# A change to a kernel

A Trainium2 kernel in Tile for eight cores. Each change is traced through the code before it is run; then its result is given, and at the end why.

## The inputs

From the reference program:

~~~python
D_MODEL = 2048
BATCH = 1
SEQ = 256
DEPTH = 1
HEAD_DIM = 64
MIX_WIDTH = D_MODEL
A_WIDTH = MIX_WIDTH // 2
B_WIDTH = MIX_WIDTH - A_WIDTH
A_HEADS = A_WIDTH // HEAD_DIM
B_Q_HEADS = B_WIDTH // HEAD_DIM
B_KV_HEADS = max(1, B_Q_HEADS // 8)
B_GROUP = B_Q_HEADS // B_KV_HEADS
KV_B_WIDTH = B_KV_HEADS * HEAD_DIM
QKV_WIDTH = 3 * A_WIDTH + B_WIDTH + 2 * KV_B_WIDTH
DILATED_PATTERNS = ((128, 1), (512, 4), (2048, 16))
SWA_WINDOW = 128
BLOCK = 128
D_FF = ((8 * D_MODEL // 3 + 255) // 256) * 256
PLE_DIM = 256
ALIBI_MAX_BIAS = 8.0
EPS = 1e-6
kernel_name = 'hybrid_dilated_swa_macaron_layer'
_drawn_inputs = setup_float32
def setup_float32(seed: int = 0) -> dict:
    key = jax.random.key(0)
    keys = jax.random.split(key, 32)
    ctr = [0]
    def nk():
        ctr[0] += 1
        return keys[ctr[0] - 1]
    def w(shape, fan_in):
        return jax.random.normal(nk(), (DEPTH,) + shape, jnp.float32) * (fan_in ** -0.5)
    def gain(n):
        return 1.0 + 0.05 * jax.random.normal(nk(), (DEPTH, n), jnp.float32)
    def small(shape, scale):
        return scale * jax.random.normal(nk(), (DEPTH,) + shape, jnp.float32)
    return {
        'x': jax.random.normal(nk(), (BATCH, SEQ, D_MODEL), jnp.float32),
        'p': jax.random.normal(nk(), (DEPTH, BATCH, SEQ, PLE_DIM), jnp.float32),
        'g_ffn1_pre': gain(D_MODEL),
        'w_ffn1_gate': w((D_MODEL, D_FF), D_MODEL),
        'w_ffn1_up': w((D_MODEL, D_FF), D_MODEL),
        'w_ffn1_down': w((D_FF, D_MODEL), D_FF),
        'g_ffn1_post': gain(D_MODEL),
        'g_mix_pre': gain(D_MODEL),
        'w_qkv': w((D_MODEL, QKV_WIDTH), D_MODEL),
        'b_qkv': small((QKV_WIDTH,), 0.02),
        'attn_sinks': small((B_KV_HEADS, B_GROUP), 1.0),
        'g_out_a': gain(A_WIDTH),
        'g_out_b': gain(B_WIDTH),
        'w_o': w((MIX_WIDTH, D_MODEL), MIX_WIDTH),
        'b_o': small((D_MODEL,), 0.02),
        'g_mix_post': gain(D_MODEL),
        'g_ffn2_pre': gain(D_MODEL),
        'w_ffn2_gate': w((D_MODEL, D_FF), D_MODEL),
        'w_ffn2_up': w((D_MODEL, D_FF), D_MODEL),
        'w_ffn2_down': w((D_FF, D_MODEL), D_FF),
        'g_ffn2_post': gain(D_MODEL),
        'g_ple_pre': gain(D_MODEL),
        'w_ple_gate': w((D_MODEL, D_MODEL), D_MODEL),
        'w_ple_proj': w((PLE_DIM, D_MODEL), PLE_DIM),
        'g_ple_post': gain(D_MODEL),
    }
def setup_float32(seed=0):
    import zlib
    import numpy as np
    out = dict(_drawn_inputs(seed))
    spreads = {}
    factors = {'g_out_b': 2.67,
     'b_o': 4.583,
     'g_ffn2_pre': 2.939,
     'g_ffn2_post': 4.181,
     'g_ple_pre': 17.917,
     'g_out_a': 3.781,
     'g_ple_post': 3.139}
    for name, (base, spread) in spreads.items():
        noise = np.random.default_rng([zlib.crc32(name.encode()), seed]).standard_normal(out[name].shape)
        drawn = base * np.exp(spread * noise) if base else spread * noise
        out[name] = jnp.asarray(drawn.astype(out[name].dtype))
    for name, factor in factors.items():
        out[name] = (out[name] * factor).astype(out[name].dtype)
    return out
def setup_inputs():
    return {k: jnp.asarray(v).astype(jnp.bfloat16) for k, v in setup_float32(0).items()}
~~~

## The kernel

This version passes the check below.

~~~python
import numpy as np
import concourse.bass as bass
from concourse import mybir
BF = mybir.dt.bfloat16
F32 = mybir.dt.float32
F32R = mybir.dt.float32r
I32 = mybir.dt.int32
ALU = mybir.AluOpType
ACT = mybir.ActivationFunctionType
AX = mybir.AxisListType
ALL = ("core_a", "core_b", "hbm")
GROUP = [list(range(8))]
D = 2048
EPS = 1e-6
MAGIC = float(0x5F3759DF)
def input_shard_spec():
    col3 = (None, None, ALL)
    own = (None, ALL)
    return {
        "w_ffn1_gate": col3, "w_ffn1_up": col3, "w_ffn1_down": col3,
        "w_ffn2_gate": col3, "w_ffn2_up": col3, "w_ffn2_down": col3,
        "w_o": col3, "w_ple_gate": col3, "w_ple_proj": col3,
        "g_ffn1_post": own, "g_mix_pre": own, "g_mix_post": own, "b_o": own,
        "g_ffn2_pre": own, "g_ffn2_post": own, "g_ple_pre": own, "g_ple_post": own,
        "g_out_a": own, "g_out_b": own,
        "attn_sinks": (None, "core_a", ("core_b", "hbm")),
    }
def tables():
    q = np.arange(128)[:, None]
    k = np.arange(128)[None, :]
    dist = np.stack([128 + q - k, q - k], axis=1)
    count = ((dist >= 0) & (dist <= 128)).astype(np.float64)
    count += (dist >= 0) & (dist % 4 == 0)
    count += (dist >= 0) & (dist % 16 == 0)
    log_a = np.where(count > 0, np.log(np.maximum(count, 1)), -1e30)
    mask_b = np.where((dist >= 0) & (dist <= 127), 0.0, -1e30)
    sub = -np.stack([log_a, mask_b], axis=1)
    c = np.arange(8)
    slopes = np.stack([2.0 ** -(c + 0.25), 2.0 ** -(c + 0.75), 2.0 ** -(c + 0.5), 2.0 ** -(c + 1.0)], axis=1)
    both = np.concatenate([dist.reshape(128, 256), sub.reshape(128, 512)], axis=1)
    return both.astype(np.float32), slopes.astype(np.float32), np.eye(128, dtype=np.float32)
class Stream:
    def __init__(self, gen, prio):
        self.gen, self.prio, self.ready, self.light = gen, prio, 0.0, False
def weave(streams):
    now = 0.0
    live = list(streams)
    cur = live[0]
    while live:
        able = [s for s in live if s.ready <= now]
        if not able:
            now = min(s.ready for s in live)
            continue
        light = [s for s in able if s.light]
        if light:
            run = min(light, key=lambda s: s.prio)
        else:
            if cur not in able:
                cur = min(able, key=lambda s: s.prio)
            run = cur
        try:
            busy, lat, at, run.light = step(next(run.gen))
        except StopIteration:
            live.remove(run)
            continue
        now += busy
        run.ready = max(now + lat, at)
def step(t):
    busy, lat, at, light = tuple(t) + (0.0, False)[len(t) - 2:]
    return busy, lat, at, light
MM = 0.0665
def kernel(tc, ins, outs):
    E = mybir.EngineType
    with tc.manual_schedule(engines={E.PE, E.DVE, E.Activation, E.Pool, E.SP}):
        build(tc, ins, outs)
def build(tc, ins, outs):
    nc = tc.nc
    V, S, PE, SP, GP = nc.vector, nc.scalar, nc.tensor, nc.sync, nc.gpsimd
    both_np, slopes_np, eye_np = tables()
    t_both = nc.inline_tensor(both_np, name="t_both")
    t_slopes = nc.inline_tensor(slopes_np, name="t_slopes")
    t_eye = nc.inline_tensor(eye_np, name="t_eye")
    with tc.sbuf_pool(name="main", bufs=1) as mp, tc.sbuf_pool(name="work", bufs=2) as wp, \
            tc.sbuf_pool(name="big", bufs=1) as bp, tc.psum_pool(name="ps", bufs=8) as pp:
        def psum(dtype=F32):
            return pp.tile([128, 512 if dtype != BF else 1024], dtype, tag="ps", name="ps")
        recent = []
        def load(out, in_, depth):
            ins_ = SP.dma_start(out=out, in_=in_)
            if len(recent) >= depth:
                tc.add_manual_dep(ins_.ins, recent[-depth].ins.name,
                                  mybir.DependencyInfo(mybir.DependencyClass.Sync, mybir.DependencyReason.DATA), reason="few loads in flight")
            recent.append(ins_)
        NEAR, FAR = 4, 3
        x_sb = mp.tile([128, 2, D], BF, tag="x_sb", name="x_sb")
        for hf in range(2):
            load(x_sb[:, hf, :], ins["x"][0, hf * 128:(hf + 1) * 128, :], 8)
        eye = mp.tile([128, 128], F32, name="eye")
        S.dma_start(out=eye[:], in_=t_eye[:, :])
        rows = mp.tile([16, 128], BF, name="rows")
        S.dma_start(out=rows[:], in_=ins["g_ffn1_pre"][0:1, :].rearrange("o (c p) -> (o c) p", p=128))
        pid_gp = GP.partition_id()
        GAINS = ("g_ffn1_post", "g_mix_pre", "g_mix_post", "b_o", "g_ffn2_pre", "g_ffn2_post", "g_ple_pre", "g_ple_post")
        wide = mp.tile([1, 8, 256], BF, name="wide")
        for i, name in enumerate(GAINS):
            S.dma_start(out=wide[0:1, i, :], in_=ins[name][0:1, :])
        NROW = 7
        rows2 = mp.tile([NROW, 128], BF, name="rows2")
        col_of = {}
        at = 0
        for name in ("g_out_a", "g_out_b"):
            S.dma_start(out=rows2[at:at + 1, :], in_=ins[name][0:1, :])
            col_of[name] = at
            at += 1
        sink_bf = mp.tile([128, 2], BF, name="sink_bf")
        S.dma_start(out=sink_bf[:], in_=ins["attn_sinks"][0, 0:1, :].to_broadcast([128, 2]))
        bq = ins["b_qkv"]
        for name, off in (("b_qa", 0), ("b_ka", 1024), ("b_va", 2048), ("b_qb", 3072)):
            GP.dma_start(out=rows2[at:at + 1, :], in_=bq[0:1, bass.ds(pid_gp * 128 + off, 128)])
            col_of[name] = at
            at += 1
        GP.dma_start(out=rows2[at:at + 1, 0:64], in_=bq[0:1, bass.ds((pid_gp // 4) * 64 + 4096, 64)])
        GP.dma_start(out=rows2[at:at + 1, 64:128], in_=bq[0:1, bass.ds((pid_gp // 4) * 64 + 4224, 64)])
        col_of["b_kvb"] = at
        slope = mp.tile([128, 4], F32, name="slope")
        GP.dma_start(out=slope[:], in_=t_slopes[bass.ds(pid_gp, 1), :].to_broadcast([128, 4]))
        GUCOLS = ((0, 256), (256, 448))
        def load_gu(n, depth):
            tiles = []
            vg = ins[f"w_ffn{n}_gate"][0].rearrange("(c p) f -> p c f", p=128)
            vu = ins[f"w_ffn{n}_up"][0].rearrange("(c p) f -> p c f", p=128)
            for g, (c0, w) in enumerate(GUCOLS):
                parts = []
                for k in range(4):
                    t = mp.tile([128, 4, 2, w], BF, tag=f"gu{g}_{k}", name=f"gu{n}_{g}_{k}")
                    load(t[:, :, 0, :], vg[:, 4 * k:4 * k + 4, c0:c0 + w], depth)
                    load(t[:, :, 1, :], vu[:, 4 * k:4 * k + 4, c0:c0 + w], depth)
                    parts.append(t)
                tiles.append(parts)
            return tiles
        def load_down(n, depth):
            v = ins[f"w_ffn{n}_down"][0].rearrange("(s r) c -> s r c", r=704)
            full = []
            for t0, nt in ((0, 2), (2, 2), (4, 1)):
                t = mp.tile([128, 8, nt, 256], BF, tag=f"wd{t0}", name=f"wd{n}_{t0}")
                for j in range(nt):
                    for sh in range(2):
                        load(t[:, 4 * sh:4 * sh + 4, j, :],
                             v[4 * sh:4 * sh + 4, (t0 + j) * 128:(t0 + j + 1) * 128, :].rearrange("s p c -> p s c"), depth)
                full.append(t)
            half = mp.tile([128, 4, 256], BF, tag="wdh", name=f"wdh{n}")
            vh = v[:, 640:704, :].rearrange("(s e) p c -> e p s c", e=2)
            load(half[0:64, :, :], vh[0], depth)
            load(half[64:128, :, :], vh[1], depth)
            return full, half
        u1_t = mp.tile([128, 4096], BF, tag="u1", name="u1")
        gu1 = load_gu(1, NEAR)
        pid_sp = SP.partition_id()
        x_own = bp.tile([128, 2, 256], BF, tag="pr1", name="x_own")
        load(x_own[:], ins["x"][0, :, bass.ds(pid_sp * 256, 256)].rearrange("(h t) c -> t h c", h=2), NEAR)
        both = bp.tile([128, 6, 128], F32, tag="sc1", name="both")
        load(both[:], t_both[:, :].rearrange("p (a k) -> p a k", k=128), NEAR)
        wd1 = load_down(1, NEAR)
        wqkv = mp.tile([128, 16, 640], BF, tag="wqkv", name="wqkv")
        vq = ins["w_qkv"][0].rearrange("(c p) f -> p c f", p=128)
        QA, KA, QB, KVB, VA = range(5)
        for i, off in ((QA, 0), (KA, 1024), (QB, 3072), (KVB, None), (VA, 2048)):
            for hk in range(2):
                ck = slice(8 * hk, 8 * hk + 8)
                if off is None:
                    load(wqkv[:, ck, i * 128:i * 128 + 64], vq[:, ck, bass.ds((pid_sp // 4) * 64 + 4096, 64)], NEAR)
                    load(wqkv[:, ck, i * 128 + 64:i * 128 + 128], vq[:, ck, bass.ds((pid_sp // 4) * 64 + 4224, 64)], NEAR)
                else:
                    load(wqkv[:, ck, i * 128:(i + 1) * 128], vq[:, ck, bass.ds(pid_sp * 128 + off, 128)], NEAR)
        wo = u1_t[:].rearrange("p (c f) -> p c f", c=16)
        p_sb = mp.tile([128, 2, 256], BF, name="p_sb")
        wpp = mp.tile([128, 2, 256], BF, name="wpp")
        later = {}
        def load_later():
            vo = ins["w_o"][0].rearrange("(c p) f -> p c f", p=128)
            for k in range(4):
                load(wo[:, 4 * k:4 * k + 4, :], vo[:, 4 * k:4 * k + 4, :], FAR)
            load(p_sb[:], ins["p"][0, 0].rearrange("(h t) c -> t h c", h=2), FAR)
            load(wpp[:], ins["w_ple_proj"][0].rearrange("(c p) f -> p c f", p=128), FAR)
            later["gu2"] = load_gu(2, FAR)
            later["wd2"] = load_down(2, FAR)
            later["wpg"] = wpg = mp.tile([128, 16, 256], BF, tag="wqkv", name="wpg")
            vp = ins["w_ple_gate"][0].rearrange("(c p) f -> p c f", p=128)
            for k in range(4):
                load(wpg[:, 4 * k:4 * k + 4, :], vp[:, 4 * k:4 * k + 4, :], FAR)
        ones_b = mp.tile([128, 512], BF, name="ones_b")
        V.memset(ones_b[:], 1.0)
        ones_r = mp.tile([128, 128], F32R, name="ones_r")
        V.memset(ones_r[:].bitcast(F32), 1.0)
        mhalf = mp.tile([128, 2], F32, name="mhalf")
        V.memset(mhalf[:], -0.5)
        eye_b = mp.tile([128, 128], BF, name="eye_b")
        V.tensor_copy(eye_b[:], eye[:])
        warm = mp.tile([128, 1], F32, name="warm")
        S.activation(warm[:], eye[:, 0:1], ACT.Exp)
        def keep_warm(n):
            pw = psum()
            for _ in range(n):
                PE.matmul(pw[:], lhsT=ones_b[:, 0:128], rhs=ones_b[:], start=True, stop=True)
        def rsqrt(ms, out):
            n = out.shape[1]
            GP.tensor_tensor(out, ms, mhalf[:, 0:n], ALU.pow)
        def bcast_rows(r, dst):
            diag = wp.tile([128, 128], F32R, name="diag")
            V.tensor_scalar(diag[:], eye[:], r, None, ALU.mult)
            yield 0.0, 0.5, 0.0, True
            pb = psum()
            PE.matmul(pb[:, 0:128], lhsT=ones_r[:], rhs=diag[:], start=True, stop=True)
            S.copy(dst, pb[:, 0:128])
        keep_warm(7)
        pre1 = mp.tile([128, 16], F32, name="pre1")
        pt = psum(BF)
        PE.transpose(pt[:, 0:16], rows[0:16, :], eye_b[0:16, 0:16])
        V.tensor_copy(pre1[:], pt[:, 0:16])
        u1 = u1_t[:].rearrange("p (h c t) -> p h c t", h=2, c=16)
        rh = [mp.tile([128, 1], F32, name=f"rh{hf}") for hf in range(2)]
        Rh = [mp.tile([128, 128], F32, name=f"Rh{hf}") for hf in range(2)]
        h2 = mp.tile([128, 2], F32, name="h2")
        bias = mp.tile([128, 4, 2, 128], F32, name="bias")
        junk = bias[:].rearrange("p h b k -> p (h b k)").bitcast(BF)
        for hf in range(2):
            for b in range(2):
                pt = psum(BF)
                ptv = pt[:].rearrange("p (c t) -> p c t", c=8)
                for j in range(8):
                    c = 8 * b + j
                    PE.transpose(ptv[:, j, :], x_sb[:, hf, c * 128:(c + 1) * 128], eye_b[:])
                V.tensor_tensor(u1[:, hf, 8 * b:8 * b + 8, :], ptv, pre1[:, 8 * b:8 * b + 8].unsqueeze(2).to_broadcast([128, 8, 128]), ALU.mult)
            S.activation(junk, x_sb[:, hf, :], ACT.Square, accum_out=h2[:, hf:hf + 1])
        def x_stats(hf):
            ms = wp.tile([128, 1], F32, name="ms")
            V.tensor_scalar(ms[:], h2[:, hf:hf + 1], 1.0 / D, EPS, ALU.mult, ALU.add)
            rsqrt(ms[:], rh[hf][:])
            yield from bcast_rows(rh[hf][:], Rh[hf][:])
        cols = mp.tile([128, NROW], F32, name="cols")
        gb = mp.tile([128, 8, 256], BF, name="gb")
        h_own = [mp.tile([128, 256], F32, name=f"h{hf}") for hf in range(2)]
        a_own = [mp.tile([128, 256], F32, name=f"a{hf}") for hf in range(2)]
        gpp = [mp.tile([128, 256], F32, name=f"gpp{k}") for k in range(3)]
        sink = mp.tile([128, 2], F32, name="sink")
        nsink = mp.tile([128, 2], F32, name="nsink")
        pT = mp.tile([128, 2, 256], BF, name="pT")
        e_sb = mp.tile([128, 2, 256], F32, name="e_sb")
        def col(name):
            c = col_of[name]
            return cols[:, c:c + 1]
        def gain(name):
            return gb[:, GAINS.index(name), :]
        def late_gains():
            pt = psum(BF)
            PE.transpose(pt[:, 0:NROW], rows2[:], eye_b[0:NROW, 0:NROW])
            V.tensor_copy(cols[:], pt[:, 0:NROW])
            for k in range(4):
                pg = psum()
                PE.matmul(pg[:], lhsT=ones_b[0:1, 0:128], rhs=wide[0:1, 2 * k:2 * k + 2, :].rearrange("o a c -> o (a c)"), start=True, stop=True)
                S.copy(gb[:, 2 * k:2 * k + 2, :], pg[:].rearrange("p (a c) -> p a c", a=2))
            for name, f in (("g_ffn1_post", 0.25), ("g_ffn2_post", 0.25), ("g_ple_post", 0.5)):
                V.tensor_scalar(gain(name), gain(name), f, None, ALU.mult)
            for k, (a, b) in enumerate((("g_ffn1_post", "g_mix_pre"), ("g_mix_post", "g_ffn2_pre"), ("g_ffn2_post", "g_ple_pre"))):
                V.tensor_tensor(gpp[k][:], gain(a), gain(b), ALU.mult)
        def late_h():
            for hf in range(2):
                V.tensor_copy(h_own[hf][:], x_own[:, hf, :])
                V.tensor_tensor(a_own[hf][:], x_own[:, hf, :], gain("g_mix_pre"), ALU.mult)
        def late_bias():
            for h in range(4):
                a = 2 + 2 * (h // 2)
                V.scalar_tensor_tensor(bias[:, h], both[:, 0:2, :], slope[:, h:h + 1], both[:, a:a + 2, :], ALU.mult, ALU.add)
            V.tensor_copy(sink[:], sink_bf[:])
            V.tensor_scalar(nsink[:], sink[:], -1.0, None, ALU.mult)
        def late_e():
            pt = psum(BF)
            ptv = pt[:, 0:512].rearrange("p (m t) -> p m t", m=2)
            for m in range(2):
                for hf in range(2):
                    PE.transpose(ptv[:, m, hf * 128:(hf + 1) * 128], p_sb[:, hf, m * 128:(m + 1) * 128], eye_b[:])
            S.copy(pT[:], ptv)
            for hf in range(2):
                pe = psum()
                for c in range(2):
                    PE.matmul(pe[:, 0:256], lhsT=pT[:, c, hf * 128:(hf + 1) * 128], rhs=wpp[:, c, :], start=(c == 0), stop=(c == 1))
                S.copy(e_sb[:, hf, :], pe[:, 0:256])
        hb = [[
            mp.tile([128, 8, 2, 128], BF, name=f"hb0_{hf}"),
            mp.tile([128, 8, 2, 128], BF, name=f"hb1_{hf}"),
            mp.tile([128, 8, 128], BF, name=f"hb2_{hf}"),
            mp.tile([128, 8, 128], BF, name=f"hb3_{hf}"),
        ] for hf in range(2)]
        ub = [mp.tile([128, 8, 2, 128], BF, name=f"ub{hf}") for hf in range(2)]
        ob = [hb[hf][0] for hf in range(2)]
        fb_all = mp.tile([128, 2, 8, 256], BF, tag="x_sb", name="fb_all")
        fb = [fb_all[:, hf] for hf in range(2)]
        sb1 = [[mp.tile([128, 8], F32, name=f"sb1_{k}_{hf}") for hf in range(2)] for k in range(3)]
        sb2 = [[mp.tile([128, 8, 2], F32, name=f"sb2_{k}_{hf}") for hf in range(2)] for k in range(3)]
        sbo = [mp.tile([128, 8, 2], F32, name=f"sbo{hf}") for hf in range(2)]
        sbp = [mp.tile([128, 8], F32, name=f"sbp{hf}") for hf in range(2)]
        shared = hb[0] + hb[1] + ub + [fb_all] + sum(sb1, []) + sum(sb2, []) + sbo + sbp
        state = {}
        def send(dst, src, pattern):
            cc = state["cc"]
            sem = state["sems"].pop(0)
            inc = cc.remote_dma_broadcast_einops(dst, src, remote_sem=sem, repeat=pattern)
            cc.wait_inc(sem, inc, acquire=[dst])
        mixes = {}
        GU_AT = ((8.2, 9.8, 11.4, 13.0), (15.7, 18.5, 21.2, 24.0))
        def mix_tail(n, gu):
            if n not in mixes:
                mixes[n] = []
                for k in range(4):
                    t = mp.tile([128, 4, 2, 64], BF, tag=f"mix{k}", name=f"mix{n}_{k}")
                    V.tensor_copy(t[:], gu[1][k][:, :, :, 384:448])
                    mixes[n].append(t)
            return mixes[n]
        def gate_up(n, gu, ucol, hf):
            R = Rh[hf]
            for g in range(3):
                if g < 2:
                    mix = None
                    regs = [(lambda c, gate=gate, i=i, g=g: gu[g][c // 4][:, c % 4, gate, i * 128:(i + 1) * 128]) for gate in range(2) for i in range(2)]
                else:
                    mix = mix_tail(n, gu)
                    regs = [(lambda c, gate=gate: gu[1][c // 4][:, c % 4, gate, 256:384]) for gate in range(2)]
                    regs.append(lambda c: mix[c // 4][:, c % 4, :, :].rearrange("p a k -> p (a k)"))
                bank = psum()
                for c in range(16):
                    if n == 1 and g < 2 and c % 4 == 0:
                        yield 0.0, 0.0, GU_AT[g][c // 4]
                    for k, w in enumerate(regs):
                        PE.matmul(bank[:, k * 128:(k + 1) * 128], lhsT=w(c), rhs=ucol(c), start=(c == 0 and k == 0), stop=(c == 15), skip_group_check=True)
                    if c % 2 and c < 15:
                        yield 2 * len(regs) * MM, 0.0
                if g == 1:
                    mix_tail(n, gu)
                if n == 1 and g == 0:
                    yield 2 * len(regs) * MM, 0.0
                    yield from x_stats(hf)
                else:
                    yield 2 * len(regs) * MM, 0.0
                if g < 2:
                    Rb = R[:].unsqueeze(1).to_broadcast([128, 2, 128])
                    bv = bank[:].rearrange("p (g i t) -> p g i t", g=2, i=2)
                    tt = wp.tile([128, 2, 128], F32, name="tt")
                    th = wp.tile([128, 2, 128], F32, name="th")
                    V.tensor_tensor(tt[:], bv[:, 0], Rb, ALU.mult)
                    S.activation(th[:], tt[:], ACT.Tanh, scale=0.5)
                    w_ = wp.tile([128, 2, 128], F32, name="w_")
                    V.tensor_tensor(w_[:], bv[:, 1], Rb, ALU.mult)
                    V.scalar_tensor_tensor(tt[:], th[:], 1.0, tt[:], ALU.add, ALU.mult)
                    src = wp.tile([128, 2, 128], BF, name="hsrc")
                    V.tensor_tensor(src[:], tt[:], w_[:], ALU.mult)
                    send(hb[hf][g][:], src[:], "R p i t -> S p R i t")
                else:
                    bv = bank[:, 0:384].rearrange("p (k t) -> p k t", k=3)
                    tt = bp.tile([128, 3, 128], F32, tag=f"tt3{hf}", name="tt3")
                    V.tensor_tensor(tt[:], bv, R[:].unsqueeze(1).to_broadcast([128, 3, 128]), ALU.mult)
                    th = wp.tile([128, 2, 128], F32, name="th")
                    S.activation(th[:, 0, :], tt[:, 0, :], ACT.Tanh, scale=0.5)
                    S.activation(th[0:64, 1, :], tt[0:64, 2, :], ACT.Tanh, scale=0.5)
                    up = wp.tile([64, 128], F32, name="uph")
                    S.copy(up[:], tt[64:128, 2, :])
                    s3 = wp.tile([128, 2, 128], F32, name="w_")
                    src = wp.tile([128, 2, 128], BF, name="hsrc")
                    V.scalar_tensor_tensor(s3[:, 0, :], th[:, 0, :], 1.0, tt[:, 0, :], ALU.add, ALU.mult)
                    V.tensor_tensor(src[:, 0, :], s3[:, 0, :], tt[:, 1, :], ALU.mult)
                    send(hb[hf][2][:], src[:, 0, :], "R p t -> S p R t")
                    V.scalar_tensor_tensor(s3[0:64, 1, :], th[0:64, 1, :], 1.0, tt[0:64, 2, :], ALU.add, ALU.mult)
                    V.tensor_tensor(src[0:64, 1, :], s3[0:64, 1, :], up[:], ALU.mult)
                    send(hb[hf][3][0:64, :, :], src[0:64, 1, :], "R p t -> S p R t")
                if n == 1 and g == 2 and hf == 0:
                    late_h()
                    late_bias()
                if n == 1 and g == 0 and hf == 1:
                    late_gains()
        def down(wd, hf, out):
            full, half = wd
            pf = psum()
            order = []
            for g in range(2):
                for s in range(8):
                    for i in range(2):
                        order.append((full[g][:, s, i, :], hb[hf][g][:, s, i, :]))
            for s in range(8):
                order.append((full[2][:, s, 0, :], hb[hf][2][:, s, :]))
            for s in range(4):
                order.append((half[:, s, :], hb[hf][3][:, 2 * s, :]))
            for k, (w, h) in enumerate(order):
                if k == 32:
                    pair = hb[hf][3][:].rearrange("p (s e) t -> p s e t", e=2)
                    V.tensor_copy(pair[64:128, :, 0, :], pair[0:64, :, 1, :])
                PE.matmul(pf[:, 0:256], lhsT=h, rhs=w, start=(k == 0), stop=(k == len(order) - 1))
                if k % 4 == 3:
                    yield 8 * MM, 0.0
            out.append(pf[:, 0:256])
        def transition(k, f, fscale, post, pre, nxt, hf):
            h, a = h_own[hf], a_own[hf]
            st = wp.tile([128, 1], F32, name="st")
            st2 = wp.tile([128, 2], F32, name="st2")
            jk = wp.tile([128, 256], BF, name="jk")
            fg = wp.tile([128, 256], F32, name="fg")
            b = wp.tile([128, 256], F32, name="b")
            S.activation(jk[:], f, ACT.Square, scale=fscale, accum_out=st[:])
            send(sb1[k][hf][:].unsqueeze(2), st[:], "R p f -> S p R f")
            V.tensor_tensor(fg[:], f, gain(post), ALU.mult)
            V.tensor_tensor(b[:], f, gpp[k][:], ALU.mult)
            S.activation(jk[:], fg[:], ACT.Square, accum_out=st2[:, 1:2])
            jk2 = wp.tile([128, 256], BF, name="jk2")
            V.tensor_tensor_reduce(jk2[:], h[:], fg[:], 2.0, 0.0, ALU.mult, ALU.add, st2[:, 0:1])
            send(sb2[k][hf][:], st2[:], "R p f -> S p R f")
            yield 0.0, 1.6, 0.0, True
            ms = wp.tile([128, 1], F32, name="ms")
            V.tensor_scalar(ms8(), sb1[k][hf][:], 1.0 / D, EPS / 8, ALU.mult, ALU.add, accum_out=ms[:])
            rf = wp.tile([128, 1], F32, name="rf")
            rsqrt(ms[:], rf[:])
            u = wp.tile([128, 256], BF, name="u")
            V.scalar_tensor_tensor(u[:], b[:], rf[:], a[:], ALU.mult, ALU.add)
            yield 0.0, 1.6, 0.0, True
            pt = psum(BF)
            for m in range(2):
                PE.transpose(pt[:, m * 128:(m + 1) * 128], u[:, m * 128:(m + 1) * 128], eye_b[:])
            uT = wp.tile([128, 2, 128], BF, name="uT")
            S.copy(uT[:], pt[:, 0:256].rearrange("p (m t) -> p m t", m=2))
            send(ub[hf][:], uT[:], "R p m t -> S p R m t")
            sm = wp.tile([128, 2], F32, name="sm")
            V.tensor_reduce(sm[:], sb2[k][hf][:].rearrange("p r f -> p f r"), AX.X, ALU.add)
            t1 = wp.tile([128, 1], F32, name="t1")
            V.scalar_tensor_tensor(t1[:], sm[:, 1:2], rf[:], sm[:, 0:1], ALU.mult, ALU.add)
            V.scalar_tensor_tensor(h[:], fg[:], rf[:], h[:], ALU.mult, ALU.add)
            V.scalar_tensor_tensor(h2[:, hf:hf + 1], t1[:], rf[:], h2[:, hf:hf + 1], ALU.mult, ALU.add)
            ms2 = wp.tile([128, 1], F32, name="ms")
            V.tensor_scalar(ms2[:], h2[:, hf:hf + 1], 1.0 / D, EPS, ALU.mult, ALU.add)
            rsqrt(ms2[:], rh[hf][:])
            if nxt is not None:
                V.tensor_tensor(a[:], h[:], gain(nxt), ALU.mult)
                yield 0.13, 1.6, 0.0, True
                yield from bcast_rows(rh[hf][:], Rh[hf][:])
                yield 0.07, 0.4
            else:
                yield 0.13, 2.5
        kaT = mp.tile([128, 256], BF, name="kaT")
        kbT = mp.tile([128, 256], BF, name="kbT")
        va = mp.tile([128, 2, 128], BF, name="va")
        vb = mp.tile([128, 2, 64], BF, name="vb")
        AT = {QA: 41.0, KA: 44.0, QB: 47.0, KVB: 50.0, VA: 53.5}
        def attention(hf, out):
            tok = slice(hf * 128, (hf + 1) * 128)
            uv = ub[hf][:].rearrange("p r m t -> p (r m) t")
            Rb = Rh[hf][:].unsqueeze(1).to_broadcast([128, 2, 128])
            nb = hf + 1
            nk = 128 * nb
            bl = bias[:, :, 2 - nb:2, :].rearrange("p h b k -> p h (b k)")
            qT = wp.tile([128, 2, 128], BF, name="qT")
            sc = bp.tile([128, 4, nk], F32, tag=f"sc{hf}", name="sc")
            pr = bp.tile([128, 4, nk], BF, tag=f"pr{hf}", name="pr")
            prT = bp.tile([128, 4, nb, 128], BF, tag=f"prT{hf}", name="prT")
            mneg = wp.tile([128, 4], F32, name="mneg")
            es = wp.tile([128, 2], F32, name="es")
            den = wp.tile([128, 4], F32, name="den")
            rden = wp.tile([128, 4], F32, name="rden")
            def proj(dst, i):
                yield 0.0, 0.0, AT[i]
                for c in range(16):
                    PE.matmul(dst, lhsT=wqkv[:, c, i * 128:(i + 1) * 128], rhs=uv[:, c, :], start=(c == 0), stop=(c == 15))
                    if c % 4 == 3:
                        yield 4 * MM, 0.0
            def scores(ab, kT):
                for j in range(2):
                    r = slice(64 * j, 64 * j + 64)
                    h = 2 * ab + j
                    ps = psum()
                    PE.matmul(ps[:, 0:nk], lhsT=qT[r, ab, :], rhs=kT[r, 0:nk], start=True, stop=True)
                    first = 1e30 if ab == 0 else nsink[:, j:j + 1]
                    V.tensor_tensor_reduce(sc[:, h, :], ps[:, 0:nk], bl[:, h, :], 1.0, first, ALU.add, ALU.min, mneg[:, h:h + 1])
                    S.activation(pr[:, h, :], sc[:, h, :], ACT.Exp, bias=mneg[:, h:h + 1], scale=-1.0, accum_out=den[:, h:h + 1])
                    if ab:
                        S.activation(es[:, j:j + 1], sink[:, j:j + 1], ACT.Exp, bias=mneg[:, h:h + 1])
                yield 0.2, 0.0
            def divide(ab):
                hh = slice(2 * ab, 2 * ab + 2)
                if ab:
                    V.tensor_tensor(den[:, hh], den[:, hh], es[:], ALU.add)
                V.reciprocal(rden[:, hh], den[:, hh])
                for h in (2 * ab, 2 * ab + 1):
                    V.tensor_scalar(pr[:, h, :], pr[:, h, :], rden[:, h:h + 1], None, ALU.mult)
            def turn(ab):
                hh = slice(2 * ab, 2 * ab + 2)
                pt = psum(BF)
                ptv = pt[:, 0:2 * nk].rearrange("p (h b q) -> p h b q", h=2, b=nb)
                for j in range(2):
                    for b in range(nb):
                        PE.transpose(ptv[:, j, b, :], pr[:, 2 * ab + j, b * 128:(b + 1) * 128], eye_b[:])
                S.copy(prT[:, hh], ptv)
            def values(ab, po):
                for j in range(2):
                    for b in range(nb):
                        vv = va[:, b, 64 * j:64 * j + 64] if ab == 0 else vb[:, b, :]
                        PE.matmul(po[64 * j:64 * j + 64, 0:128], lhsT=vv, rhs=prT[:, 2 * ab + j, b, :], start=(b == 0), stop=(b == nb - 1))
            while hf == 1 and "keys" not in later:
                yield 0.0, 0.1
            pa = psum()
            yield from proj(pa[:, 0:128], QA)
            yield from proj(pa[:, 128:256], KA)
            ta = wp.tile([128, 2, 128], F32, name="tt")
            V.tensor_tensor(ta[:], pa[:, 0:256].rearrange("p (a t) -> p a t", a=2), Rb, ALU.mult)
            V.tensor_scalar(qT[:, 0, :], ta[:, 0, :], col("b_qa"), -0.125, ALU.add, ALU.mult)
            S.activation(kaT[:, tok], ta[:, 1, :], ACT.Identity, bias=col("b_ka"))
            pb = psum()
            yield from proj(pb[:, 0:128], QB)
            yield from scores(0, kaT)
            yield from proj(pb[:, 128:256], KVB)
            tb = wp.tile([128, 2, 128], F32, name="th")
            V.tensor_tensor(tb[:], pb[:, 0:256].rearrange("p (a t) -> p a t", a=2), Rb, ALU.mult)
            kc = col("b_kvb")
            S.activation(kbT[0:64, tok], tb[0:64, 1, :], ACT.Identity, bias=kc[0:64])
            S.activation(kbT[64:128, tok], tb[0:64, 1, :], ACT.Identity, bias=kc[0:64])
            V.tensor_scalar(qT[:, 1, :], tb[:, 0, :], col("b_qb"), -0.125, ALU.add, ALU.mult)
            vbT = wp.tile([128, 128], BF, name="vbT")
            V.tensor_scalar(vbT[64:128, :], tb[64:128, 1, :], kc[64:128], None, ALU.add)
            divide(0)
            yield 0.0, 0.0, AT[VA] if hf == 0 else 0.0
            pv = psum()
            for c in range(16):
                if c == 8:
                    yield from scores(1, kbT)
                PE.matmul(pv[:, 0:128], lhsT=uv[:, c, :], rhs=wqkv[:, c, VA * 128:VA * 128 + 128], start=(c == 0), stop=(c == 15))
            S.activation(va[:, hf, :], pv[:, 0:128], ACT.Copy, scale=rh[hf][:])
            pt = psum(BF)
            PE.transpose(pt[:, 0:64], vbT[64:128, :], eye_b[64:128, 64:128])
            turn(0)
            V.tensor_copy(vb[:, hf, :], pt[:, 0:64])
            later["keys"] = True
            divide(1)
            yield 1.3, 0.8, 0.0, True
            po = [psum(), psum()]
            values(0, po[0])
            turn(1)
            yield 0.4, 0.5, 0.0, True
            values(1, po[1])
            og = wp.tile([128, 2, 128], BF, name="og")
            V.tensor_scalar(og[:, 0, :], po[0][:, 0:128], col("b_va"), col("g_out_a"), ALU.add, ALU.mult)
            V.tensor_scalar(og[:, 1, :], po[1][:, 0:128], col("g_out_b"), None, ALU.mult)
            send(ob[hf][:], og[:], "R p m t -> S p R m t")
            q = wp.tile([128, 2, 128], BF, name="oq")
            S.activation(q[:, 0, :], po[0][:, 0:128], ACT.Square, bias=col("b_va"))
            S.activation(q[:, 1, :], po[1][:, 0:128], ACT.Square)
            yield 0.3, 1.1, 0.0, True
            ps = psum()
            for j in range(2):
                PE.matmul(ps[:, j:j + 1], lhsT=q[:, j, :], rhs=ones_b[:, 0:1], start=True, stop=True)
            st = wp.tile([128, 2], F32, name="ost")
            V.tensor_copy(st[:], ps[:, 0:2])
            send(sbo[hf][:], st[:], "R p f -> S p R f")
            yield 0.1, 1.6
            ms = wp.tile([128, 2], F32, name="oms")
            for j in range(2):
                V.tensor_scalar(ms8(), sbo[hf][:, :, j], 1.0 / 1024, EPS / 8, ALU.mult, ALU.add, accum_out=ms[:, j:j + 1])
            ro = wp.tile([128, 2], F32, name="ro")
            rsqrt(ms[:], ro[:])
            pw = psum()
            for a in range(2):
                for s in range(8):
                    PE.matmul(pw[:, a * 256:(a + 1) * 256], lhsT=ob[hf][:, s, a, :], rhs=wo[:, a * 8 + s, :], start=(s == 0), stop=(s == 7))
                yield 16 * MM, 0.0
            f = wp.tile([128, 256], F32, name="f")
            V.scalar_tensor_tensor(f[:], pw[:, 256:512], ro[:, 1:2], gain("b_o"), ALU.mult, ALU.add)
            V.scalar_tensor_tensor(f[:], pw[:, 0:256], ro[:, 0:1], f[:], ALU.mult, ALU.add)
            out.append(f[:])
            yield 0.0, 0.9
        def ms8():
            jk = wp.tile([128, 8], F32, name="ms8")
            return jk[:]
        def ple(hf):
            tok = slice(hf * 128, (hf + 1) * 128)
            uv = ub[hf][:].rearrange("p r m t -> p (r m) t")
            rhh = wp.tile([128, 1], F32, name="rhh")
            V.tensor_scalar(rhh[:], rh[hf][:], 0.5, None, ALU.mult)
            pg = psum()
            for c in range(16):
                PE.matmul(pg[:, 0:256], lhsT=uv[:, c, :], rhs=later["wpg"][:, c, :], start=(c == 0), stop=(c == 15))
                if c % 4 == 3:
                    yield 8 * MM, 0.0
            th = wp.tile([128, 256], F32, name="th")
            S.activation(th[:], pg[:, 0:256], ACT.Tanh, scale=rhh[:])
            pr = wp.tile([128, 256], F32, name="tt")
            V.scalar_tensor_tensor(pr[:], th[:], 1.0, e_sb[:, hf, :], ALU.add, ALU.mult)
            st = wp.tile([128, 1], F32, name="st")
            jk = wp.tile([128, 256], BF, name="jk")
            S.activation(jk[:], pr[:], ACT.Square, scale=0.5, accum_out=st[:])
            send(sbp[hf][:].unsqueeze(2), st[:], "R p f -> S p R f")
            V.tensor_tensor(pr[:], pr[:], gain("g_ple_post"), ALU.mult)
            yield 0.0, 2.4, 0.0, True
            ms = wp.tile([128, 1], F32, name="ms")
            V.tensor_scalar(ms8(), sbp[hf][:], 1.0 / D, EPS / 8, ALU.mult, ALU.add, accum_out=ms[:])
            r = wp.tile([128, 1], F32, name="rf")
            rsqrt(ms[:], r[:])
            o = wp.tile([128, 256], BF, name="u")
            V.scalar_tensor_tensor(o[:], pr[:], r[:], h_own[hf][:], ALU.mult, ALU.add)
            send(fb[hf], o[:], "R p f -> S p R f")
            SP.dma_start(out=outs[0][0, tok, :], in_=fb[hf].rearrange("p r f -> p (r f)"))
            yield 0.0, 3.0
        def half(hf):
            yield from gate_up(1, gu1, lambda c: u1[:, hf, c, :], hf)
            if hf == 1:
                load_later()
            yield 0.0, 3.0
            pf = []
            yield from down(wd1, hf, pf)
            yield from transition(0, pf[0], 0.5, "g_ffn1_post", "g_mix_pre", "g_ffn2_pre", hf)
            f = []
            yield from attention(hf, f)
            if hf == 0:
                late_e()
            yield from transition(1, f[0], 1.0, "g_mix_post", "g_ffn2_pre", "g_ple_pre", hf)
            uv = ub[hf][:].rearrange("p r m t -> p (r m) t")
            yield from gate_up(2, later["gu2"], lambda c: uv[:, c, :], hf)
            yield 0.0, 3.0
            pf = []
            yield from down(later["wd2"], hf, pf)
            yield from transition(2, pf[0], 0.5, "g_ffn2_post", "g_ple_pre", None, hf)
            yield from ple(hf)
        with tc.collective(replica_groups=GROUP, shared_outs=[t[:] for t in shared], sems=48) as cc:
            state["cc"], state["sems"] = cc, list(cc.sems)
            weave([Stream(half(0), 0), Stream(half(1), 1)])
~~~

## The check

Each version is built for the chip and then run in the instruction-level simulator with its race detector on. The run must end, and the outputs must be finite and agree with the reference within bounds. A version can fail by a data race, a semaphore race, a deadlock, NaN or inf, wrong values, a read of memory that it has not written, or a refusal by the build. The simulator fills memory that was never written with NaN and refuses most reads of bytes that still belong to an earlier tile. Tile gives a tile its slot at its first write; tiles of one tag take their slots in the order in which the code first writes them, while other ready work may be reordered; a deadlock over slots is found when the kernel is built. The race detector takes semaphore waits and drains, with what follows from them, as order. Queue order serves between TensorE's matmuls and transposes, except in the row-tile case below; on another engine it does not order a compute instruction's write after an earlier compute instruction's read, whatever the distance. It also counts as data races, when nothing orders them, two engines on one PSUM bank and 32-partition quadrant, reads included; two matmuls from different row tiles of one tiling mode into one bank and quadrant; and two Pool instructions in which different Q7 cores both read or both write the same 16 partitions, the cores being counted from each operand's start partition. A wait on an engine's compute instruction covers its earlier compute instructions. Most reads of SBUF or PSUM bytes last written under another tensor's name are refused, padding included.

## Change 1, to the kernel above

~~~diff
--- before.py
+++ after.py
@@ -25,20 +25,9 @@
         "g_out_a": own, "g_out_b": own,
         "attn_sinks": (None, "core_a", ("core_b", "hbm")),
     }
-def tables():
-    q = np.arange(128)[:, None]
-    k = np.arange(128)[None, :]
-    dist = np.stack([128 + q - k, q - k], axis=1)
-    count = ((dist >= 0) & (dist <= 128)).astype(np.float64)
-    count += (dist >= 0) & (dist % 4 == 0)
-    count += (dist >= 0) & (dist % 16 == 0)
-    log_a = np.where(count > 0, np.log(np.maximum(count, 1)), -1e30)
-    mask_b = np.where((dist >= 0) & (dist <= 127), 0.0, -1e30)
-    sub = -np.stack([log_a, mask_b], axis=1)
+def slopes_table():
     c = np.arange(8)
-    slopes = np.stack([2.0 ** -(c + 0.25), 2.0 ** -(c + 0.75), 2.0 ** -(c + 0.5), 2.0 ** -(c + 1.0)], axis=1)
-    both = np.concatenate([dist.reshape(128, 256), sub.reshape(128, 512)], axis=1)
-    return both.astype(np.float32), slopes.astype(np.float32), np.eye(128, dtype=np.float32)
+    return np.stack([2.0 ** -(c + 0.25), 2.0 ** -(c + 0.75), 2.0 ** -(c + 0.5), 2.0 ** -(c + 1.0)], axis=1).astype(np.float32)
 class Stream:
     def __init__(self, gen, prio):
         self.gen, self.prio, self.ready, self.light = gen, prio, 0.0, False
@@ -76,10 +65,7 @@
 def build(tc, ins, outs):
     nc = tc.nc
     V, S, PE, SP, GP = nc.vector, nc.scalar, nc.tensor, nc.sync, nc.gpsimd
-    both_np, slopes_np, eye_np = tables()
-    t_both = nc.inline_tensor(both_np, name="t_both")
-    t_slopes = nc.inline_tensor(slopes_np, name="t_slopes")
-    t_eye = nc.inline_tensor(eye_np, name="t_eye")
+    t_slopes = nc.inline_tensor(slopes_table(), name="t_slopes")
     with tc.sbuf_pool(name="main", bufs=1) as mp, tc.sbuf_pool(name="work", bufs=2) as wp, \
             tc.sbuf_pool(name="big", bufs=1) as bp, tc.psum_pool(name="ps", bufs=8) as pp:
         def psum(dtype=F32):
@@ -95,10 +81,10 @@
         x_sb = mp.tile([128, 2, D], BF, tag="x_sb", name="x_sb")
         for hf in range(2):
             load(x_sb[:, hf, :], ins["x"][0, hf * 128:(hf + 1) * 128, :], 8)
-        eye = mp.tile([128, 128], F32, name="eye")
-        S.dma_start(out=eye[:], in_=t_eye[:, :])
         rows = mp.tile([16, 128], BF, name="rows")
         S.dma_start(out=rows[:], in_=ins["g_ffn1_pre"][0:1, :].rearrange("o (c p) -> (o c) p", p=128))
+        dist = wp.tile([128, 2, 128], I32, name="tt")
+        GP.iota(dist[:], pattern=[[-128, 2], [-1, 128]], base=128, channel_multiplier=1)
         pid_gp = GP.partition_id()
         GAINS = ("g_ffn1_post", "g_mix_pre", "g_mix_post", "b_o", "g_ffn2_pre", "g_ffn2_post", "g_ple_pre", "g_ple_post")
         wide = mp.tile([1, 8, 256], BF, name="wide")
@@ -133,8 +119,10 @@
                 parts = []
                 for k in range(4):
                     t = mp.tile([128, 4, 2, w], BF, tag=f"gu{g}_{k}", name=f"gu{n}_{g}_{k}")
-                    load(t[:, :, 0, :], vg[:, 4 * k:4 * k + 4, c0:c0 + w], depth)
-                    load(t[:, :, 1, :], vu[:, 4 * k:4 * k + 4, c0:c0 + w], depth)
+                    step_c = 4 if w == 256 else 2
+                    for c in range(0, 4, step_c):
+                        for i, src in enumerate((vg, vu)):
+                            load(t[:, c:c + step_c, i, :], src[:, 4 * k + c:4 * k + c + step_c, c0:c0 + w], depth)
                     parts.append(t)
                 tiles.append(parts)
             return tiles
@@ -156,22 +144,19 @@
         u1_t = mp.tile([128, 4096], BF, tag="u1", name="u1")
         gu1 = load_gu(1, NEAR)
         pid_sp = SP.partition_id()
-        x_own = bp.tile([128, 2, 256], BF, tag="pr1", name="x_own")
-        load(x_own[:], ins["x"][0, :, bass.ds(pid_sp * 256, 256)].rearrange("(h t) c -> t h c", h=2), NEAR)
-        both = bp.tile([128, 6, 128], F32, tag="sc1", name="both")
-        load(both[:], t_both[:, :].rearrange("p (a k) -> p a k", k=128), NEAR)
         wd1 = load_down(1, NEAR)
         wqkv = mp.tile([128, 16, 640], BF, tag="wqkv", name="wqkv")
         vq = ins["w_qkv"][0].rearrange("(c p) f -> p c f", p=128)
         QA, KA, QB, KVB, VA = range(5)
         for i, off in ((QA, 0), (KA, 1024), (QB, 3072), (KVB, None), (VA, 2048)):
-            for hk in range(2):
-                ck = slice(8 * hk, 8 * hk + 8)
-                if off is None:
+            for hk in range(4):
+                ck = slice(4 * hk, 4 * hk + 4)
+                if off is not None:
+                    load(wqkv[:, ck, i * 128:(i + 1) * 128], vq[:, ck, bass.ds(pid_sp * 128 + off, 128)], NEAR)
+                elif hk % 2:
+                    ck = slice(4 * hk - 4, 4 * hk + 4)
                     load(wqkv[:, ck, i * 128:i * 128 + 64], vq[:, ck, bass.ds((pid_sp // 4) * 64 + 4096, 64)], NEAR)
                     load(wqkv[:, ck, i * 128 + 64:i * 128 + 128], vq[:, ck, bass.ds((pid_sp // 4) * 64 + 4224, 64)], NEAR)
-                else:
-                    load(wqkv[:, ck, i * 128:(i + 1) * 128], vq[:, ck, bass.ds(pid_sp * 128 + off, 128)], NEAR)
         wo = u1_t[:].rearrange("p (c f) -> p c f", c=16)
         p_sb = mp.tile([128, 2, 256], BF, name="p_sb")
         wpp = mp.tile([128, 2, 256], BF, name="wpp")
@@ -194,10 +179,32 @@
         V.memset(ones_r[:].bitcast(F32), 1.0)
         mhalf = mp.tile([128, 2], F32, name="mhalf")
         V.memset(mhalf[:], -0.5)
+        both = bp.tile([128, 6, 128], F32, tag="sc1", name="both")
+        df, sub_a, sub_b = both[:, 0:2, :], both[:, 2:4, :], both[:, 4:6, :]
+        eye = mp.tile([128, 128], F32, name="eye")
         eye_b = mp.tile([128, 128], BF, name="eye_b")
-        V.tensor_copy(eye_b[:], eye[:])
+        V.tensor_copy(df, dist[:])
+        V.tensor_scalar(eye_b[:], df[:, 1, :], 0.0, None, ALU.is_equal)
+        V.tensor_scalar(eye[:], df[:, 1, :], 0.0, None, ALU.is_equal)
+        low = wp.tile([128, 2, 128], I32, name="th")
+        cnt = wp.tile([128, 2, 128], F32, name="w_")
+        V.tensor_single_scalar(low[:], dist[:], 3, ALU.bitwise_and)
+        V.tensor_scalar(cnt[:], low[:], 0, None, ALU.is_equal)
+        V.tensor_single_scalar(low[:], dist[:], 15, ALU.bitwise_and)
+        V.scalar_tensor_tensor(cnt[:], low[:], 0.0, cnt[:], ALU.is_equal, ALU.add)
+        V.scalar_tensor_tensor(cnt[:], df, 128.0, cnt[:], ALU.is_le, ALU.add)
+        V.scalar_tensor_tensor(cnt[:], df, 0.0, cnt[:], ALU.is_ge, ALU.mult)
+        V.tensor_scalar(sub_a, cnt[:], 0.0, 1e30, ALU.is_equal, ALU.mult)
+        part = wp.tile([128, 2, 128], F32, name="th")
+        for c in (2, 3):
+            V.tensor_scalar(part[:], cnt[:], float(c), -float(np.log(c)), ALU.is_equal, ALU.mult)
+            V.tensor_tensor(sub_a, sub_a, part[:], ALU.add)
+        V.tensor_scalar(sub_b, df, 0.0, 1e30, ALU.is_lt, ALU.mult)
+        V.tensor_scalar(part[:], df, 127.0, 1e30, ALU.is_gt, ALU.mult)
+        V.tensor_tensor(sub_b, sub_b, part[:], ALU.add)
         warm = mp.tile([128, 1], F32, name="warm")
-        S.activation(warm[:], eye[:, 0:1], ACT.Exp)
+        S.activation(warm[:], mhalf[:, 0:1], ACT.Exp)
+        pid_act = S.partition_id()
         def keep_warm(n):
             pw = psum()
             for _ in range(n):
@@ -222,7 +229,9 @@
         Rh = [mp.tile([128, 128], F32, name=f"Rh{hf}") for hf in range(2)]
         h2 = mp.tile([128, 2], F32, name="h2")
         bias = mp.tile([128, 4, 2, 128], F32, name="bias")
-        junk = bias[:].rearrange("p h b k -> p (h b k)").bitcast(BF)
+        gb = mp.tile([128, 8, 256], BF, name="gb")
+        h_own = [mp.tile([128, 256], F32, name=f"h{hf}") for hf in range(2)]
+        junk = gb[:].rearrange("p a c -> p (a c)")
         for hf in range(2):
             for b in range(2):
                 pt = psum(BF)
@@ -232,14 +241,14 @@
                     PE.transpose(ptv[:, j, :], x_sb[:, hf, c * 128:(c + 1) * 128], eye_b[:])
                 V.tensor_tensor(u1[:, hf, 8 * b:8 * b + 8, :], ptv, pre1[:, 8 * b:8 * b + 8].unsqueeze(2).to_broadcast([128, 8, 128]), ALU.mult)
             S.activation(junk, x_sb[:, hf, :], ACT.Square, accum_out=h2[:, hf:hf + 1])
+        for hf in range(2):
+            S.copy(h_own[hf][:], x_sb[:, hf, bass.ds(pid_act * 256, 256)])
         def x_stats(hf):
             ms = wp.tile([128, 1], F32, name="ms")
             V.tensor_scalar(ms[:], h2[:, hf:hf + 1], 1.0 / D, EPS, ALU.mult, ALU.add)
             rsqrt(ms[:], rh[hf][:])
             yield from bcast_rows(rh[hf][:], Rh[hf][:])
         cols = mp.tile([128, NROW], F32, name="cols")
-        gb = mp.tile([128, 8, 256], BF, name="gb")
-        h_own = [mp.tile([128, 256], F32, name=f"h{hf}") for hf in range(2)]
         a_own = [mp.tile([128, 256], F32, name=f"a{hf}") for hf in range(2)]
         gpp = [mp.tile([128, 256], F32, name=f"gpp{k}") for k in range(3)]
         sink = mp.tile([128, 2], F32, name="sink")
@@ -265,8 +274,7 @@
                 V.tensor_tensor(gpp[k][:], gain(a), gain(b), ALU.mult)
         def late_h():
             for hf in range(2):
-                V.tensor_copy(h_own[hf][:], x_own[:, hf, :])
-                V.tensor_tensor(a_own[hf][:], x_own[:, hf, :], gain("g_mix_pre"), ALU.mult)
+                V.tensor_tensor(a_own[hf][:], h_own[hf][:], gain("g_mix_pre"), ALU.mult)
         def late_bias():
             for h in range(4):
                 a = 2 + 2 * (h // 2)
@@ -398,6 +406,7 @@
             out.append(pf[:, 0:256])
         def transition(k, f, fscale, post, pre, nxt, hf):
             h, a = h_own[hf], a_own[hf]
+            last = k == 2 and hf == 1
             st = wp.tile([128, 1], F32, name="st")
             st2 = wp.tile([128, 2], F32, name="st2")
             jk = wp.tile([128, 256], BF, name="jk")
@@ -411,7 +420,9 @@
             jk2 = wp.tile([128, 256], BF, name="jk2")
             V.tensor_tensor_reduce(jk2[:], h[:], fg[:], 2.0, 0.0, ALU.mult, ALU.add, st2[:, 0:1])
             send(sb2[k][hf][:], st2[:], "R p f -> S p R f")
-            yield 0.0, 1.6, 0.0, True
+            if last:
+                keep_warm(4)
+            yield 0.0, 2.4, 0.0, True
             ms = wp.tile([128, 1], F32, name="ms")
             V.tensor_scalar(ms8(), sb1[k][hf][:], 1.0 / D, EPS / 8, ALU.mult, ALU.add, accum_out=ms[:])
             rf = wp.tile([128, 1], F32, name="rf")
@@ -440,6 +451,8 @@
                 yield from bcast_rows(rh[hf][:], Rh[hf][:])
                 yield 0.07, 0.4
             else:
+                if last:
+                    keep_warm(6)
                 yield 0.13, 2.5
         kaT = mp.tile([128, 256], BF, name="kaT")
         kbT = mp.tile([128, 256], BF, name="kbT")
@@ -547,29 +560,31 @@
             q = wp.tile([128, 2, 128], BF, name="oq")
             S.activation(q[:, 0, :], po[0][:, 0:128], ACT.Square, bias=col("b_va"))
             S.activation(q[:, 1, :], po[1][:, 0:128], ACT.Square)
-            yield 0.3, 1.1, 0.0, True
+            yield 0.3, 0.8, 0.0, True
             ps = psum()
             for j in range(2):
                 PE.matmul(ps[:, j:j + 1], lhsT=q[:, j, :], rhs=ones_b[:, 0:1], start=True, stop=True)
             st = wp.tile([128, 2], F32, name="ost")
             V.tensor_copy(st[:], ps[:, 0:2])
             send(sbo[hf][:], st[:], "R p f -> S p R f")
-            yield 0.1, 1.6
+            yield 0.1, 2.2, 0.0, True
             ms = wp.tile([128, 2], F32, name="oms")
             for j in range(2):
                 V.tensor_scalar(ms8(), sbo[hf][:, :, j], 1.0 / 1024, EPS / 8, ALU.mult, ALU.add, accum_out=ms[:, j:j + 1])
             ro = wp.tile([128, 2], F32, name="ro")
             rsqrt(ms[:], ro[:])
+            yield 0.0, 0.4
             pw = psum()
             for a in range(2):
                 for s in range(8):
                     PE.matmul(pw[:, a * 256:(a + 1) * 256], lhsT=ob[hf][:, s, a, :], rhs=wo[:, a * 8 + s, :], start=(s == 0), stop=(s == 7))
-                yield 16 * MM, 0.0
+                    if s % 4 == 3:
+                        yield 8 * MM, 0.0
             f = wp.tile([128, 256], F32, name="f")
             V.scalar_tensor_tensor(f[:], pw[:, 256:512], ro[:, 1:2], gain("b_o"), ALU.mult, ALU.add)
             V.scalar_tensor_tensor(f[:], pw[:, 0:256], ro[:, 0:1], f[:], ALU.mult, ALU.add)
             out.append(f[:])
-            yield 0.0, 0.9
+            yield 0.0, 0.3, 0.0, True
         def ms8():
             jk = wp.tile([128, 8], F32, name="ms8")
             return jk[:]
~~~

### Trace

1. Hunks in order.
- `tables()` shrinks to `slopes_table()`; `t_both` and `t_eye` go.
- The `eye` DMA goes; `GP.iota` fills `dist` (work pool, tag "tt", I32 [128,2,128]).
- `load_gu` splits its w=448 loads in two.
- `x_own` (tag pr1) and the `both` load go; `wqkv` loads run over four quarters.
- VectorE builds `both`, `eye`, `eye_b` through `low` and `part` ("th") and `cnt` ("w_"); `warm` reads `mhalf`; `pid_act` is new.
- `gb` and `h_own` are allocated earlier; `junk` moves from `bias` to `gb`.
- `S.copy` fills `h_own` from `x_sb`; `late_h` reads `h_own`.
- `transition` gains `keep_warm(4)` and `keep_warm(6)` for `last`, and a longer yield.
- Yields in `attention` change.

2. Does the iota give the old table? `base=128`, multiplier 1, steps -128 and -1 give 128 + p - 128b - k. For p=0: b=0, k=0 gives 128; b=1, k=127 gives -127. For p=127, b=0, k=0 gives 255. The old stack is `128 + q - k, q - k`, so every entry matches. The output is 1024 bytes per partition, as for other "tt" tiles, and it lies in SBUF, which GpSimd may write.

3. Is the count right? `low = dist & 3`, then `cnt = (low == 0)`. The next pair adds `(dist & 15) == 0`, then `df <= 128`, and the last multiplies by `df >= 0`. For dist=0: 1+1+1=3. For 5: 1. For 132: 1+0+0=1. For 144: 2. For 129: 0. For -4: (1+0+1)*0=0. The old code gives the same. The bitwise steps take and give I32; the Trainium skill's page on DVE scalar operands says AND is exact on the raw 32-bit lane with a raw immediate, so negative values are harmless. Comparisons on `low` convert small integers, exact below 2^24.

4. Are the subtracted tables right? `sub_a` is 1e30 where cnt is 0, then -log 2 and -log 3 are added where cnt is 2 or 3; at cnt 1 it stays 0. That is the negative of the old `log_a`. `sub_b` is 1e30 below 0 or above 127, and the two conditions never meet. `late_bias` reads `both[:, 0:2]` and `both[:, a:a + 2]` with a = 2 or 4, which are exactly `df`, `sub_a`, `sub_b`. All 6×128 columns are written before this read. The values agree.

5. Is the identity sound? `df[:, 1, :]` is p - k, equal to 0 only on the diagonal. Both `eye` (F32) and `eye_b` (BF) are written before the first `PE.transpose` and before `bcast_rows`. The old read `eye[:, 0:1]` in `warm` became `mhalf[:, 0:1]`, written by the memset above. Nobody reads `eye` before its writer.

6. Slots of the borrowed tags. "tt": `dist` is first, with its last reader `bitwise_and` by 15; `gate_up` takes later tiles. "th": `low`, then `part`, two buffers; `low` has its last read before `part` is written. "w_": `cnt` is read in the loop for c=2 and c=3, all before any `gate_up` instruction. Every release depends only on instructions written earlier, so no slot cycle arises. `both` in "sc1" is released by `late_bias`, called in half 0 during its first `gate_up`; `sc` of half 1 is first written in its attention, which is gated from 41.0 on.

7. `load_gu`: for w=448, `step_c`=2 and c takes 0 and 2; for k=3, c=2 the source is chunks 14:16 and the target `t[:, 2:4, i, :]`. All four chunks and both gates are covered. For w=256 the single trip is c=0. The names `i`, `src` and `c` are local. The loads remain throttled by `recent[-depth]`, an earlier instruction of the same queue, so no backward wait appears.

8. `wqkv`: for a given offset, hk 0 to 3 covers 0:4, 4:8, 8:12, 12:16. For KVB, only hk=1 and hk=3 load, with `slice(4 * hk - 4, 4 * hk + 4)` being 0:8 and 8:16. All 16 chunks are there.

9. `junk` in `gb`: 8×256 BF is 2048 elements, equal to the 2048 of `x_sb[:, hf, :]`. Could the Square overwrite gains? Both Square activations are written before `late_gains`, whose `S.copy` is the next writer, and Tile tracks the overlap on one tile. Could a gain be read before it is written, picking up junk? `late_h` runs at the end of half 0's g=2; `late_gains` runs after half 1's g=0. Running `weave`: at 8.2 half 1 takes chunks 0-3, to 9.26, and yields for 9.8; half 0 takes chunks 0-7, to about 11.39, and yields for 11.4; half 1 finishes g=0 about 14.6; its light wait hands over to half 0, which ends g=0 near 16.7. Half 0's g=1 has a chunk gated at 24.0, so g=2 ends later. `late_gains` comes first.

10. `h_own` from `x_sb[:, hf, bass.ds(pid_act * 256, 256)]`. The largest start is 7*256=1792, ending at 2048, in bounds. Columns pid*256 are the ones `x_own` loaded. The slice steps along the free dimension only, leaving partitions to dim 0. BF start offsets are even bytes. The register is the ACT engine's own, and the instruction runs on ACT. Does `fb_all`, sharing tag "x_sb", overtake it? The copy is written before the collective opens, and the release of `x_sb` includes it. Later `h[:]` updates are VectorE writes to the same tile, tracked. `a_own` multiplies the same bf16 value held as fp32.

11. `keep_warm` in `transition`: `psum()` takes a bank, PE writes all of it with start=True, and no one reads it. The reads of `pf` by S and V are already written above it, so they do not depend on the later bank. Live banks at that time are few (`pf`, `ple`'s `pg`, the warm one) against 8. TensorE writes among themselves keep queue order, at full-array tiles.

12. Yield changes alter only the interleaving. `ro` and `oms` now cross a yield; each half allocates one and the tags hold two. `fg`, `b`, `rf` are one per half as well. Do readers still follow `load_later`? It is written when half 1 ends its first `gate_up`, soon after 24, while half 0's `wo` reads come after `AT[VA]`=53.5. Sends per half are unchanged, so the 48 semaphores are consumed in number as before. In the split `pw` loop, the bank stays open across a yield, with no other group in it.

13. Space: `x_own` lived in tag "pr1", whose size `pr` sets; borrowed tiles are no larger than their tag sizes. No growth shows.

14. Weighing: no fault was found. The riskiest access is the register-offset `S.copy` out of `x_sb`, closed by the bounds of `pid_act * 256` and by its place before the collective. Residual doubt lies in builder acceptance of the integer scalars in `tensor_single_scalar` and `tensor_scalar`, which the Trainium skill does not settle. The forecast is a pass.

Verdict before the run: it passes the check (chance of passing: 84 in 100).

### Result

The version passed the check.

## Why change 1 passed

A near version deadlocked:

~~~text
concourse.bass_interp.DeadlockException: Deadlock detected!
Tile fb_all_329 (needed by I-351, InstRemoteDMABroadcastHostgenTriggerAnt from kernel.py::639) is waiting for a slot of tag 'x_sb' of pool 'main' (bufs=1); all of that tag's slots are held by x_sb_108.
If the tiles on a line above must be live at the same time, raise bufs= for their tag or give some of them another tag.
Core 0, ins I-352, InstRegisterAlu from kernel.py::639 deadlocked waiting for instruction I-351, InstRemoteDMABroadcastHostgenTriggerAnt from kernel.py::639 to start in instruction I-352
[cut]
~~~

From that version to this one:

~~~diff
--- before.py
+++ after.py
@@ -231,4 +231,5 @@
         bias = mp.tile([128, 4, 2, 128], F32, name="bias")
         gb = mp.tile([128, 8, 256], BF, name="gb")
+        h_own = [mp.tile([128, 256], F32, name=f"h{hf}") for hf in range(2)]
         junk = gb[:].rearrange("p a c -> p (a c)")
         for hf in range(2):
@@ -241,4 +242,6 @@
                 V.tensor_tensor(u1[:, hf, 8 * b:8 * b + 8, :], ptv, pre1[:, 8 * b:8 * b + 8].unsqueeze(2).to_broadcast([128, 8, 128]), ALU.mult)
             S.activation(junk, x_sb[:, hf, :], ACT.Square, accum_out=h2[:, hf:hf + 1])
+        for hf in range(2):
+            S.copy(h_own[hf][:], x_sb[:, hf, bass.ds(pid_act * 256, 256)])
         def x_stats(hf):
             ms = wp.tile([128, 1], F32, name="ms")
@@ -247,5 +250,4 @@
             yield from bcast_rows(rh[hf][:], Rh[hf][:])
         cols = mp.tile([128, NROW], F32, name="cols")
-        h_own = [mp.tile([128, 256], F32, name=f"h{hf}") for hf in range(2)]
         a_own = [mp.tile([128, 256], F32, name=f"a{hf}") for hf in range(2)]
         gpp = [mp.tile([128, 256], F32, name=f"gpp{k}") for k in range(3)]
@@ -273,5 +275,4 @@
         def late_h():
             for hf in range(2):
-                S.copy(h_own[hf][:], x_sb[:, hf, bass.ds(pid_act * 256, 256)])
                 V.tensor_tensor(a_own[hf][:], h_own[hf][:], gain("g_mix_pre"), ALU.mult)
         def late_bias():
~~~

The place most open to breaking is the single slot of tag `x_sb`, which `fb_all` takes over from `x_sb`. The line that keeps it right is `S.copy(h_own[hf][:], x_sb[:, hf, bass.ds(pid_act * 256, 256)])`, now written before `tc.collective(... shared_outs=...)`. So every reader of `x_sb` precedes the first instruction that needs `fb_all`.

The near version read `x_sb` in `late_h`, inside the woven streams. Its message says `fb_all_329`, needed by I-351, waits for a slot held by `x_sb_108`. Counted through the printed hunks, line 639 of the near version is `with tc.collective(...)`, so I-351, a remote broadcast trigger, is none of the sends but belongs to the collective's opening, where `fb_all` is in `shared_outs`. The slot could be freed only after the late copies.

Those copies did not run, or the slot would have come free. They sit on ScalarE behind `Tanh` work that needs `Rh`. `Rh` needs `rsqrt`, a GpSimd instruction, which likely queues behind I-351. I-352 waiting for I-351 to start shows that queue stuck. The message does not print the whole cycle.

The deciding rule is that a tile gets its slot at its first write and the old tile must have been released. It comes from the stated check and the message. Hunks 2 and 4 move the copy.

On a chip. No chip run of this version is shown, and a pass in the simulator leaves that open.

The trace in hindsight. Step 10 decided it: "written before the collective opens". It did not follow the queues that a later copy would have blocked.

Step 12 has several false details. "`ro` and `oms` now cross a yield": only `ro` does, as the last use of `oms` is `rsqrt(ms[:], ro[:])`, before the new yield, and `ro` crossed the yields of the `pw` loop already in the old code. "soon after 24": after the 24.0 gate a half still owes 1.06 for the last quarter of g=1 and 3.19 for g=2, so `load_later` comes no earlier than about 28.3 in the cost model, still well before 53.5. "the 48 semaphores are consumed": each half sends 21 times (four in each `gate_up`, three in each of three transitions, two in `attention`, two in `ple`), so 42 of the 48 are taken. "`fg`, `b`, `rf` are one per half": each half allocates three of `fg` and `b` and four of `rf`, with one of each live at a time. "with no other group in it" holds only for open groups, since `pw` also keeps the finished sum of `a` = 0 while `a` = 1 accumulates.

The result settles step 14's doubt about integer scalars for the builder and simulator. No step rested on left-out lines.

To carry over. When a tile shared with a collective takes over a single-slot tag, check that every read of the earlier tile is written before the collective opens, and not in work that must wait for a queue the collective occupies.
